# A change to a kernel

A Trainium2 kernel in raw Bass. Each change is traced through the code before it is run; then its result is given, and at the end why.

## The inputs

From the reference program:

~~~python
D_MODEL = 1024
BATCH = 1
SEQ = 512
DEPTH = 2
DEC_BATCH = 8
DEC_SEQ = 1
PAST_LEN = 2048
PAGE_SIZE = 128
N_A_LAYERS = DEPTH // 2
N_B_LAYERS = DEPTH - N_A_LAYERS
GROUP_CH = 16
N_GROUPS = D_MODEL // GROUP_CH
STATE_P = 64
DT_MIN = 0.001
DT_MAX = 0.1
N_HEADS = 16
HEAD_NOPE = 64
HEAD_ROPE = 32
HEAD_V = 64
KV_RANK = 256
Q_RANK = 384
ROPE_BASE = 10000.0
Q_BLOCK = 128
D_FF = 2816
FFN_RES = 0.5
EPS = 1e-6
NEG_BIG = -1e30
kernel_name = "yoco_s5_mla_macaron_step"
~~~

The reference program's inputs, by name, type and shape:

~~~text
x_prompt: float32 [1, 512, 1024]
x_sample: float32 [8, 1, 1024]
state_s5_re: float32 [1, 8, 64, 64]
state_s5_im: float32 [1, 8, 64, 64]
cache_ckv: float32 [160, 128, 256]
cache_kpe: float32 [160, 128, 32]
page_table: int32 [8, 16]
ffn_norm: float32 [2, 2, 1024]
ffn_w_gate: float32 [2, 2, 1024, 2816]
ffn_w_up: float32 [2, 2, 1024, 2816]
ffn_w_down: float32 [2, 2, 2816, 1024]
mix_norm: float32 [2, 1024]
s5_a_re: float32 [1, 64, 64]
s5_a_im: float32 [1, 64, 64]
s5_log_dt: float32 [1, 64]
s5_b_re: float32 [1, 64, 64, 16]
s5_b_im: float32 [1, 64, 64, 16]
s5_c_re: float32 [1, 64, 16, 64]
s5_c_im: float32 [1, 64, 16, 64]
s5_d: float32 [1, 1024]
s5_w_glu_v: float32 [1, 1024, 1024]
s5_w_glu_g: float32 [1, 1024, 1024]
mla_w_dq: float32 [1, 1024, 384]
mla_q_norm: float32 [1, 384]
mla_w_uq: float32 [1, 384, 16, 96]
mla_qn_norm: float32 [1, 64]
mla_qr_norm: float32 [1, 32]
mla_w_o: float32 [1, 1024, 1024]
kv_in_norm: float32 [1024]
kv_w_dkv: float32 [1024, 288]
kv_c_norm: float32 [256]
kv_kpe_norm: float32 [32]
kv_w_uk: float32 [256, 16, 64]
kv_w_uv: float32 [256, 16, 64]
~~~

## The kernel

This version passes the check below. Parts that the changes do not touch are left out, as marked.

~~~python
import math
from contextlib import ExitStack
import numpy as np
import concourse.bass as bass
from concourse import mybir
F32 = mybir.dt.float32
F32R = mybir.dt.float32r
I32 = mybir.dt.int32
BF16 = mybir.dt.bfloat16
ALU = mybir.AluOpType
ACT = mybir.ActivationFunctionType
AX = mybir.AxisListType
P = 128
D = 1024
KD = D // P
SEQ = 512
NB = 8
# ... lines 18 to 24 left out
NG = 64
# ... lines 26 to 29 left out
NBK = 8
SCAN_T = 4
QP = 4
NPAIR = NG // 2
NH = 16
DN = 64
DR = 32
DQ = DN + DR
DV = 64
R = 256
RT = R // P
QR = 384
QT = QR // P
PAST = 2048
# ... lines 44 to 53 stand in the diff
KB = PAST // NQ
NEG = -1e30
G_FFN = [[0, 8], [16, 24]]
G_MIX = [32, 40]
G_KV, G_Q, G_C, G_D, G_QN, G_QR, G_KPE, G_ROWS = 48, 56, 59, 61, 69, 70, 71, 72
C_ID, C_MASK, C_ROT, C_BD = 0, 128, 256, 384
C_COS, C_SIN = 512, 512 + TOK
C_ST = C_SIN + TOK
C_PAR = C_ST + 64
C_IND = C_PAR + 2
# ... lines 64 to 70 stand in the diff
Q_POS = (0, 2, 1, 3)
GROUPS = ((0, 1, 2, 3), (4, 5, 6, 7), (8, 9, 10))
PLAIN = 2
TOGETHER = NF // 2 - PLAIN
O_B11, O_T1, O_T2, O_B21, O_T3, O_B22, O_T4 = range(7)
NQT = 3 * NH // 4
Q_ORDER = [NH // 2 + g for g in range(NH // 4)] + list(range(NH // 2))
NSS = len(S_STEPS)
AFTER_CH = 2 * NPG * (R + DR) - (NQT + 2 * RT) * TOK
XQ = 48
XW = NCH + NB
NB8 = NCH // NBK
W_LAM, W_B, W_BT, W_MU = 1, 2, 3, 4
# ... lines 84 to 89 left out
def constants():
# ... lines 91 to 97 left out
    c[:, C_BD:C_BD + P] = (q[:, None] // 32) == (q[None, :] // 32)
    inv = (np.float32(10000.0) ** (-np.arange(DR // 2, dtype=np.float32) / np.float32(DR // 2))).astype(np.float32)
    pos = np.concatenate([np.arange(SEQ), np.full(NB, PAST)]).astype(np.float32)
    ang = (pos[None, :] * inv[q % (DR // 2)][:, None]).astype(np.float32)
    c[:, C_COS:C_COS + TOK] = np.cos(ang)
    c[:, C_SIN:C_SIN + TOK] = np.sin(ang)
    c[:, C_ST:C_ST + 64] = (q[:, None] % 64) == np.arange(64)[None, :]
    for h in range(2):
        c[:, C_PAR + h] = (q // GC) % 2 == h
    for h in range(2):
        c[:, C_IND + NH - 2 + h] = (q // DN == h) / DN
    for h in range(4):
        c[:, C_INR + NH - 4 + Q_POS[h]] = (q // DR == h) / DR
# ... lines 111 to 116 stand in the diff
    def __init__(self):
        self.nk = []
        self.dmas = []
        self.at = {}
    def add(self, name, nk, dmas=1):
        self.at.setdefault(name, len(self.nk))
        self.nk.append(nk)
        self.dmas.append(dmas)
    def arrived(self, n):
        return 16 * sum(self.dmas[m] for m in range(n % 2, n + 1, 2))
def plan():
    s = Slots()
    for _ in range(2):
# ... lines 130 to 172 left out
        self.before = [max((m for m in range(n) if self.buf[m] == self.buf[n]), default=None) for n in range(self.n)]
# ... lines 174 to 188 left out
class Chain:
    def __init__(self, eng, sem):
        self.eng, self.sem, self.n = eng, sem, 0
    def __call__(self, ins):
        self.n = self.n + 1
        ins.then_inc(self.sem, 1)
        self.eng.wait_ge(self.sem, self.n)
def yoco_step(nc, inp, out):
# ... lines 197 to 201 left out
    ctx = ExitStack()
    with ctx:
        def take(scope, *tensors):
            return [scope.enter_context(nc.sbuf_tensor(*t)) for t in tensors]
        def sem(name):
            return ctx.enter_context(nc.semaphore(name))
        with ExitStack() as s:
            ctcw, = take(s, ("ctcw", [P, 2, KD * TOK], F32))
            ctc = ctcw[:, :, KD * (TOK - SEQ):].rearrange("p r (n j c) -> p r n j c", n=NPAIR, j=L)
        xh, xl = take(ctx, ("xh", [P, KD, TOK], F32R), ("xl", [P, KD, TOK], F32R))
        x, sq, ta, tb, cst, gain, cT, kpT, ones, epsc, epsw, sd, rstd, rstc, rbc = take(
            ctx, ("x", [P, KD, TOK], F32), ("sq", [P, 2, TOK], F32), ("ta", [P, 2, TOK], F32),
            ("tb", [P, 2, TOK], F32), ("cst", [P, C_COLS], F32), ("gain", [P, G_ROWS], F32),
            ("cT", [P, RT, TOK], F32), ("kpT", [P, TOK], F32), ("ones", [P, P], F32), ("epsc", [P, 2], F32),
            ("epsw", [P, HP], F32), ("sd", [P, 2 * QTR], F32), ("rstd", [P, QTR], F32), ("rstc", [P, 2 * QTR], F32), ("rbc", [P, TOK], F32))
        with ExitStack() as s:
            third = take(s, *[(f"third{j}", [P, HF * P], F32R) for j in range(2)])
        raw = take(ctx, *[(f"raw{j}", [P, HF * P], F32) for j in range(2)])
        with ExitStack() as s:
# ... lines 221 to 227 stand in the diff
            xof, = take(s, ("xof", [P, 7, 4, HALF], F32))
        with ExitStack() as s:
            yo, yso = take(s, ("yo", [P, 4, D], F32), ("yso", [NB, D], F32))
        with ExitStack() as s:
            xol, xoh, rw = take(s, ("xol", [P, 7, 4, HALF], F32R), ("xoh", [P, 7, 4, HALF], F32R), ("rw", [P, 2, 4 * D], F32))
        with ExitStack() as s:
            bp, tmpc, lamc = take(s, ("bp", [P, KD, L, 2, NS], F32), ("tmpc", [P, 2, 2, KD * NS], F32),
                                  ("lamc", [P, 2, KD, NS], F32))
            with ExitStack() as a:
                xin, xsin, grow = take(a, ("xin", [P, 4, D], F32), ("xsin", [NB, D], F32),
                                       ("grow", [P, P], F32))
            with ExitStack() as a:
                h0, = take(a, ("h0", [P, 2 * HF, TOK], F32R))
            with ExitStack() as a:
                xsr, sn, ct0, us, usm, last_in, fin, row_tmp = take(
                    a, ("xsr", [P, NPAIR, 2, NBK, NB8], F32), ("sn", [P, 2, NPAIR, NB], F32), ("ct0", [P, 2, KD, P], F32),
                    ("us", [P, KD, NB], F32), ("usm", [P, NG, NB + 1], F32), ("last_in", [P, 2, NPAIR], F32),
                    ("fin", [P, 2, NPAIR], F32), ("row_tmp", [P, 2, SEQ], F32))
                xs = xsr[:, :, :, :, :].rearrange("p n r m b -> p r n m b")
        with ExitStack() as s:
            with ExitStack() as m:
                wsh, = take(m, ("wsh", [P, NG, 2 * NS], F32))
            tsh, yr2, stmp, mu = take(
                s, ("tsh", [P, NG, L, GC], F32), ("yr2", [P, 2, SEQ], F32), ("stmp", [P, 2, 512], F32), ("mu", [P, NBK, 4, NPAIR], F32))
        with ExitStack() as s:
            kpad, ckf, kpf, kw, cko, cks = take(s, ("kpad", [P, 18, TOK], F32), ("ckf", [P, RT, TOK], F32),
                                                ("kpf", [P, TOK], F32), ("kw", [P, RT + 1, TOK], F32),
                                                ("cko", [P, 4, R + DR], F32), ("cks", [NB, R + DR], F32))
        with ExitStack() as s:
            qlat, qpe, snew = take(s, ("qlat", [P, RT, NB, HP], F32), ("qpe", [P, NB, 4, HP], F32),
                                   ("snew", [NB, NB, HP], F32))
            with ExitStack() as m:
                qq, chh, chl, _ = take(m, ("qq", [P, NQT, TOK], F32), ("chh", [P, RT, TOK], F32R),
                                       ("chl", [P, RT, TOK], F32R), ("after_ch", [P, AFTER_CH], F32))
                with ExitStack() as a:
                    cqf, _, cqh, cql, qsq, uk, ukT = take(
                        a, ("cqf", [P, QT, TOK], F32), ("after_cq", [P, 4 * SEQ - QT * TOK], F32), ("cqh", [P, QT, TOK], F32R), ("cql", [P, QT, TOK], F32R),
                        ("qsq", [P, 2, TOK], F32), ("uk", [P, RT, NH * DN], F32), ("ukT", [P, NH // 2, RT, P], F32))
                with ExitStack() as a:
                    qs, kk, vv, pp, pT, maskb, identb, mx, nm, sm, rs = take(
# ... lines 268 to 270 left out
            with ExitStack() as m:
                w4h, w4l = take(m, ("w4h", [P, 2, KD * P], F32R), ("w4l", [P, 2, KD * P], F32R))
            with ExitStack() as m:
                cb0, kb0, cb1, kb1 = take(m, ("cb0", [P, NPG, R], F32), ("kb0", [P, NPG, DR], F32),
                                          ("cb1", [P, NPG, R], F32), ("kb1", [P, NPG, DR], F32))
                cbT, cb2, mb, nmb, lb, ob, mrow, lrow, grow1, nrow, trow, own_s, own_w = take(
                    m, ("cbT", [P, RT, PAST], F32), ("cb2", [P, NPG, R], F32), ("mb", [P, NB], F32), ("nmb", [P, NB], F32),
                    ("lb", [P, NB], F32), ("ob", [P, NB, R], F32),
                    ("mrow", [NB, NQ, HP], F32), ("lrow", [NB, NQ, HP], F32), ("grow1", [NB, HP], F32),
                    ("nrow", [NB, HP], F32), ("trow", [NB, HP], F32), ("own_s", [NB, HP], F32), ("own_w", [NB, NB, HP], F32))
                kb2 = be0[:, :, :].rearrange("p k m -> p (k m)")[:, 0:NPG * DR].rearrange("p (g e) -> p g e", g=NPG)
                cb, kb = [cb0, cb1, cb2], [kb0, kb1, kb2]
        ps = ctx.enter_context(nc.psum_tensor("ps", [P, 8, 512], F32))
# ... lines 284 to 290 left out
        sum_1, sum_2, sum_3 = (be0[:, :, :].rearrange("p k m -> p (k m)"), cT[:, :, :].rearrange("p r t -> p (r t)")[:, 0:D],
                               cst[:, C_COS:C_COS + D])
# ... lines 293 to 299 left out
        s0r = tb[:, 0, 0:2 * NPAIR * NB].rearrange("p (j m) -> p j m", j=4)
        carried = tb[:, 0, 0:2 * NPAIR * NB].rearrange("p (r n b) -> p r n b", r=2, n=NPAIR)
        c0 = cT[:, :, :].rearrange("p r t -> p (r t)")[:, 0:2 * NPAIR * GC].rearrange("p (r n c) -> p r n c", r=2, n=NPAIR)
        be1 = cst[:, C_COS:C_COS + KD * P].rearrange("p (t m) -> p t m", t=KD)
        be = (be0[:, :, :], be1)
        ktc = sq[:, :, :].rearrange("p a t -> p (a t)")[:, 0:KD * P].rearrange("p (t j c) -> p t j c", t=KD, j=L)
        kfree = kpT[:, 0:512]
        s0 = tb[:, 1, 0:2 * NPAIR * NB].rearrange("p (r n b) -> p r n b", r=2, n=NPAIR)
        mu2 = rstc[:, 0:2 * 4 * NPAIR].rearrange("p (k w n) -> p k w n", k=2, w=4)
        xsf = rbc[0:2 * NPAIR, 0:P]
# ... lines 310 to 320 left out
        def place(t, n=8):
            first = 8 * (0, 4, 5, 6, 1, 2, 3, 7)[t]
            return slice(first, first + n)
# ... lines 324 to 336 left out
        uv = cb[2][:, :, :].rearrange("p g r -> p (g r)")[:, 0:RT * NH * DV].rearrange("p (t m) -> p t m", t=RT)
        pb = ta[:, 0, 0:KB]
        pbT = ta[:, 1, 0:NQ * P].rearrange("p (m q) -> p m q", m=NQ)
# ... lines 340 to 342 left out
        ident = cst[:, C_ID:C_ID + P]
        cosT, sinT = cst[:, C_COS:C_COS + TOK], cst[:, C_SIN:C_SIN + TOK]
# ... lines 345 to 347 left out
        c_in, g_in, p_in, g_zero, filled = sem("c_in"), sem("g_in"), sem("p_in"), sem("g_zero"), sem("filled")
# ... lines 349 to 368 left out
        a_k, a_ke, a_v, a_ve, a_mk, a_s, a_m, a_e, a_p, a_t, a_te, a_to, a_o, a_oh, a_ol, a_kp = (sem("att_" + n) for n in (
            "k", "k_sb", "v", "v_sb", "mask", "s", "max", "exp", "p", "tr", "tr_a", "tr_d", "o", "oh", "ol", "kpe"))
        a_qs = [sem("att_qs0"), sem("att_qs1")]
        d_in, d_kin = [sem(f"dec_in{j}") for j in range(3)], [sem(f"pool_in{j}") for j in range(3)]
        d_uv, d_pt, d_t, d_ta, d_td, d_s, d_m, d_e, d_pt2, d_pe, d_o, d_oe, d_rt, d_w, d_we, d_ws, d_wp, d_l, d_fin, d_of, d_oh, d_ol = (
            sem("dec_" + n) for n in ("uv", "pt", "tr", "tr_a", "tr_d", "s", "max", "exp", "p_tr", "p_sb", "o", "o_sb", "rows",
# ... lines 375 to 378 left out
        r_w, r_wsh, r_tap, r_tsh, r_new, s_us = x_in[2], gf_in, c_in, [x_in[4], c_in], g_in, g_tr
# ... lines 380 to 396 left out
        NORM = {"ffn00": 1, "s5": 2, "ffn01": 3, "kv": 4, "ckv": 5, "mla": 6, "ffn11": 7}
# ... lines 398 to 459 left out
        T0, T1_ = slice(0, HALF), slice(HALF, TOK)
# ... lines 461 to 463 left out
        DEC = slice(HP * (NQ - 1), P)
        ROOT_ROWS, ROOT_COLS, DEC_RB, DEC_Q = 2, NH // 4 + 1, 1, NH // 4 + 1
        root_p, root_m = (sd[:, P * j:P * j + P].rearrange("p (t h) -> p t h", t=NQ) for j in range(2))
# ... lines 467 to 469 left out
        def query_cols(par):
            def part(first, width, at_):
                def of_(buf, as_read=False):
                    rows = buf[par][:, 0:QT * 4 * DQ].rearrange("p (k m) -> p k m", k=QT)
                    if as_read:
                        return rows.rearrange("p k (h d) -> p k h d", d=DQ)[:, :, :, first:first + width]
                    return rows[:, :, at_:at_ + 4 * width].rearrange("p k (h d) -> p k h d", d=width)
                return of_
            def rotary(b):
                def of_(buf, as_read=False):
                    rows = buf[par][:, 0:QT * 4 * DQ].rearrange("p (k m) -> p k m", k=QT)
                    if as_read:
                        return rows.rearrange("p k (a b d) -> p k a b d", a=2, b=2)[:, :, :, b, DN:DQ]
# ... lines 483 to 530 stand in the diff
                at_ = (1152, 896, 512, 0)[t]
                return pp[:, h, at_:at_ + w]
            buf, at_ = ((sq, 256), (sq, 0), (tb, 0), (ta, 0))[t]
            return buf[:, h, at_:at_ + w]
        def chunk_scan(own, tt, tmp, hi, done, evacuated, beside=None):
            mid, ahead = hi // 2, 3
            def block(lo, hi, m, b0, b1):
                return xs[:, :, lo:hi, 0, b0 + 1:min(b1 + 1, NB8)] if m == NBK - 1 else xs[:, :, lo:hi, m + 1, b0:b1]
            def advance(lo, hi, dst, src, coef, w):
                n = hi - lo
                both = [tmp[:, i, 0:2 * n * w].rearrange("p (r n b) -> p r n b", r=2, n=n) for i in range(2)]
                for i in range(2):
                    got = tt(both[i], coef[:, 2 * i:2 * i + 2, lo:hi].unsqueeze(3).to_broadcast([P, 2, n, w]),
# ... lines 544 to 550 left out
            own.eng.wait_ge(evacuated, KD // 2)
            for m in range(1, ahead + 1):
                within(0, mid, m)
            own.eng.wait_ge(evacuated, KD)
# ... lines 555 to 568 left out
            for n0 in range(0, hi, QP):
# ... lines 570 to 579 left out
                for r in range(2):
                    part = xs[:, r, n0:n0 + QP, 1:NBK, 1:NB8]
                    got = tt(part, part, both[0][r], ALU.add)
                got.then_inc(done, 1)
                own.eng.wait_ge(done, n0 // QP + 1)
# ... lines 585 to 587 left out
        block = ctx.enter_context(nc.Block())
        @block.sync
        def _(sp):
# ... lines 591 to 598 left out
            def ffn(name):
# ... lines 600 to 604 left out
                def stage1(f, n):
                    load(n, par, gate[:, :, bass.ds(f * P, P)], KD)
                    load(n + 1, 1 - par, up[:, :, bass.ds(f * P, P)], KD)
# ... lines 608 to 630 left out
            def load_seven(name, i):
# ... lines 632 to 638 left out
                if kind[0] == "pair":
                    cols = slice(2 * kind[1] * P, 2 * (kind[1] + 1) * P)
# ... lines 641 to 678 left out
            def tap_rows(half):
                sp.wait_ge(s_x, KD + KD // 2 * (half + 1))
                tiles = slice(KD // 2 * half, KD // 2 * (half + 1))
# ... lines 682 to 695 left out
            with sp.Fori(2, KD) as d:
                load(d * 2 + b, b % 2, gv[:, :, bass.ds(d * P, P)], KD)
                load(d * 2 + (b + 1), (b + 1) % 2, gg[:, :, bass.ds(d * P, P)], KD)
# ... lines 699 to 722 left out
                n, par = PR0 + q, (PR0 + q) % 2
                sp.wait_ge(w_lo, n - 1)
                for o, src in ((0, ukd), (2 * RT, uvd)):
                    sp.dma_start(raw[par][:, o * P:(o + 2 * RT) * P].rearrange("p (t m) -> p t m", t=RT),
                                 src[:, :, 2 * q * P:2 * (q + 1) * P]).then_inc(w_in[par], 16)
            wo = inp["mla_w_o"][0].rearrange("(k p) f -> p k f", p=P)
            load_quad(0)
            load_quad(1)
            def nope_rows(i):
                for h in range(2):
                    sp.dma_start(qs[0:DN, 2 * (i % 2) + h, :], qq[DN * h:DN * h + DN, i, 0:SEQ]).then_inc(a_qs[i % 2], 16)
            def rope_rows(i):
                sp.wait_ge(q_rdy, i // 2 + 1)
# ... lines 736 to 742 stand in the diff
            for j in range(4):
                sp.dma_start(kk[DN:DQ, j, :], kpT[DN:DQ, 0:SEQ]).then_inc(a_kp, 16)
            nope_rows(1)
            rope_rows(0)
            rope_rows(1)
            for i in range(2, NH // 2):
                if i % 2 == 0 and i // 2 + 1 < NH // 4:
                    load_quad(i // 2 + 1)
                elif i % 2 == 0:
                    load(WO0, WO0 % 2, wo[:, :, 0:P], KD)
# ... lines 753 to 762 stand in the diff
                load(WO0 + d, (WO0 + d) % 2, wo[:, :, d * P:d * P + P], KD)
            sp.wait_ge(d_ol, 1)
            load_seven("ffn11", 0)
            for d in range(KD - 2, KD):
                load(WO0 + d, (WO0 + d) % 2, wo[:, :, d * P:d * P + P], KD)
            loads_seven("ffn11", 1)
            for d0, d1 in ((0, 4), (4, 6), (6, 7), (7, 8)):
                sp.wait_ge(y_sb, d1)
                sp.wait_ge(y_sa, YA_0 + d1)
                cols = slice(d0 * P, d1 * P)
                sp.dma_start(out[0][0].rearrange("(t p) d -> p t d", p=P)[:, :, cols], yo[:, :, cols]).then_inc(y_out, 16)
                if d1 in (4, 7):
                    cols = slice(0 if d1 == 4 else 4 * P, d1 * P)
                    sp.dma_start(out[1][:, 0, cols], yso[:, cols]).then_inc(y_out, 16)
                elif d1 == KD:
                    sp.dma_start(out[1][:, 0, cols], yso[:, cols]).then_inc(y_out, 16)
            sp.wait_ge(y_out, 16 * 7)
            sp.wait_ge(k_out, 64)
            sp.wait_ge(s_fo, 96)
        @block.scalar
        def _(act):
            own = Chain(act, ach)
            run = nc.scalar.activation
            act.dma_start(cst[:, 0:P], inp["consts"][:, 0:P]).then_inc(id_in, 16)
# ... lines 787 to 793 stand in the diff
                size = slots.nk[n] * P if width is None else width
                act.wait_ge(w_in[par_], slots.arrived(n))
                if n >= 2:
                    act.wait_ge(w_used, n - 1)
                run(wh[par_][:, 0:size], raw[par_][:, 0:size], ACT.Copy).then_inc(w_hi, 1)
            def his(n, width=None):
                hi(n, n % 2, width)
            def his_q(n):
                act.wait_ge(w_in[n % 2], slots.arrived(n))
                act.wait_ge(w_used, n - 1)
                for part in query_cols(n % 2):
                    last = run(part(wh), part(raw, True), ACT.Copy)
                last.then_inc(w_hi, 1)
            def hi_loop(n0, i, step, size):
                par_ = n0 % 2
                act.wait_ge(w_in[par_], i * (8 * step) + slots.arrived(n0))
# ... lines 810 to 829 left out
            act.dma_start(cst[:, P:C_COS], inp["consts"][:, P:C_COS]).then_inc(c_in, 16)
            act.dma_start(cst[:, C_ST:C_COLS], inp["consts"][:, C_ST:C_COLS]).then_inc(c_in, 16)
            act.dma_start(cst[0:NG, C_COS:C_COS + D], inp["consts"][0:NG, C_GRP:C_ALL]).then_inc(c_in, 16)
# ... lines 833 to 858 left out
            def seven(name):
# ... lines 860 to 953 left out
                if name == "ffn10":
                    act.wait_ge(z_lo, Z["lo"] + sv.start[group[-1]] + 6)
                    act.dma_start(cst[:, C_COS:C_ST], inp["consts"][:, C_COS:C_ST]).then_inc(t_in, 16)
# ... lines 957 to 1039 left out
            run(xsr[:, :, :, 0, 0:1], ident[:, 0:2 * NPAIR].rearrange("p (n r o) -> p n r o", r=2, o=1), ACT.Copy, scale=0.0)
# ... lines 1041 to 1052 left out
            for h in range(2):
                rows = slice(NS * h, NS * h + NS)
# ... lines 1055 to 1058 left out
            new_ps = ps[:, 0:2, 0:NPAIR * (NB + 1)].rearrange("p r (n b) -> p r n b", b=NB + 1)
# ... lines 1060 to 1101 left out
            run(xsf, ps[0:2 * NPAIR, FIN_BANK, P:2 * P], ACT.Copy).then_inc(s_fe, 1)
            act.wait_ge(s_fe, 2)
            for r in range(2):
                act.dma_start(out[2 + r][0, 0].rearrange("(n h) p -> n (h p)", h=2), xsf[NPAIR * r:NPAIR * r + NPAIR, :]).then_inc(s_fo, 16)
            act.dma_start(cst[:, C_COS:C_ST], inp["consts"][:, C_COS:C_ST]).then_inc(t_in, 16)
# ... lines 1107 to 1174 left out
            def keys(i):
                act.wait_ge(a_k, i + 1)
                for h in range(2):
                    last = run(kk[0:DN, 2 * (i % 2) + h, :], ps[DN * h:DN * h + DN, i if i < 2 else 7, :], ACT.Copy)
                last.then_inc(a_ke, 1)
            keys(0)
            keys(1)
            run(identb[:, :], ident, ACT.Copy)
            run(maskb[:, :], cst[:, C_MASK:C_MASK + P], ACT.Copy).then_inc(a_mk, 1)
# ... lines 1184 to 1214 left out
            def turned(b, q):
                act.wait_ge(d_t, b * 9 + q + 1)
# ... lines 1217 to 1223 left out
            for i in range(NH // 2):
# ... lines 1225 to 1234 left out
                if i + 2 < NH // 2:
                    keys(i + 2)
# ... lines 1237 to 1248 left out
            for b in range(NB):
                if b + 1 < NB:
                    turned(b + 1, 0)
                else:
                    act.wait_ge(d_o, NB - 1)
                    for j in range(2):
                        act.wait_ge(w_in[(WO0 + j) % 2], slots.arrived(WO0 + 2 + j))
# ... lines 1256 to 1263 left out
                act.wait_ge(d_o, b + 1)
# ... lines 1265 to 1269 left out
            run(lat_rows, ps[:, 5, :].rearrange("p (g l) -> p g l", g=NB // NQ), ACT.Copy).then_inc(d_le, 1)
            act.wait_ge(d_of, 1)
            run(xh[:, :, SEQ:TOK], of[:, :, :], ACT.Copy).then_inc(d_oh, 1)
            for d in range(KD):
                if d < 2:
                    n = WO0 + 4 + d
                    act.wait_ge(w_in[n % 2], slots.arrived(n))
# ... lines 1277 to 1289 left out
        def _(dve):
# ... lines 1291 to 1301 left out
            def los_q(n):
                dve.wait_ge(w_hi, n + 1)
                for part in query_cols(n % 2):
                    last = tt(part(wl), part(raw, True), part(wh), ALU.subtract)
# ... lines 1306 to 1370 left out
            def seven(name):
# ... lines 1372 to 1438 left out
                for c, group in enumerate(GROUPS):
                    apart = c == LAST and name in NEXT
                    for p in group:
                        n0, r = sv.start[p], rounds(p)
                        g, u = gbuf(p), ubufs(p)
                        if p < PLAIN:
                            for f in (2 * p, 2 * p + 1):
                                for mat in range(2):
# ... lines 1447 to 1454 left out
                                    if name == "ffn10" and n == 0:
                                        rms(NORM["ckv"], rstc, 2 * QTR)
# ... lines 1457 to 1550 left out
            def kv_norm():
                dve.wait_ge(rb_rdy, NORM["ckv"])
# ... lines 1553 to 1602 left out
            def lambda_columns():
                dve.wait_ge(s_e, 2)
                for w in range(3):
                    for h in range(2):
                        for c, r, sign in ((0, 0, 1.0), (1, 1, 1.0), (2, 1, -1.0), (3, 0, 1.0)):
                            first = (2 * w + r) * NG + h
                            if w < 2 or c < 2:
                                last = ts(lst[NS * h:NS * h + NS, w, c, :], ps[0:NS, 6, first:first + NG - 1:2], sign, None, ALU.mult)
# ... lines 1611 to 1639 left out
            def power_products(j):
# ... lines 1641 to 1646 left out
                re, im = (lst[:, 0, i, :].unsqueeze(2).to_broadcast([P, NPAIR, GC]) for i in range(2))
# ... lines 1648 to 1662 left out
            own(V.tensor_reduce(same, cst[:, C_ST:C_ST + NS].rearrange("p (k c) -> p c k", c=GC), AX.X, ALU.add))
# ... lines 1664 to 1691 left out
            def new_low(part):
                dve.wait_ge(s_q6, part + 1)
                tiles = (slice(0, 4), slice(4, 6), slice(6, KD))[part]
# ... lines 1695 to 1702 left out
            chunk_scan(own, tt, stmp, NPAIR, s_sc, s_xe, first_tiles)
# ... lines 1704 to 1792 left out
            def values(q, part):
                if part and q != 1:
                    dve.wait_ge(w_used, PR0 + q + 1)
                else:
                    dve.wait_ge(a_v, (1, 2 + part, 4, 5)[q])
                if q >= 2:
                    dve.wait_ge(a_o, 2 * q - 2)
                bank = (part, 7 - part, 7, 7)[q]
                copy(vv[:, q % 2, 2 * part:2 * part + 2, :], ps[:, bank, :].rearrange("p (t m) -> p t m", t=2)).then_inc(a_ve, 1)
# ... lines 1802 to 1845 left out
            def weighted(i):
                dve.wait_ge(a_oh, i + 1)
                tt(xl[:, i, 0:SEQ], ps[:, 6, :], xh[:, i, 0:SEQ], ALU.subtract).then_inc(a_ol, 1)
# ... lines 1849 to 1853 left out
            def turned(b, q):
                dve.wait_ge(d_t, b * 9 + q + 1)
# ... lines 1856 to 1894 left out
            for b in range(NB):
# ... lines 1896 to 1904 left out
                if b >= 1:
                    dve.wait_ge(d_o, b)
                copy(pbT[:, :, :], ps[:, 4, :].rearrange("p (m q) -> p m q", m=NQ)).then_inc(d_pe, 1)
# ... lines 1908 to 1916 left out
            copy(mrow[:, :, :], ps[0:NB, 7, 0:P].rearrange("p (q h) -> p q h", q=NQ))
            own(copy(lrow[:, :, :], ps[0:NB, 7, P:2 * P].rearrange("p (q h) -> p q h", q=NQ)))
# ... lines 1919 to 1921 left out
            tt(mrow[:, :, :], mrow[:, :, :], grow1[:, :].unsqueeze(1).to_broadcast([NB, NQ, HP]), ALU.subtract).then_inc(d_w, 1)
# ... lines 1923 to 1928 left out
            tt(mrow[:, :, :], mrow[:, :, :], grow1[:, :].unsqueeze(1).to_broadcast([NB, NQ, HP]), ALU.mult)
            tt(own_w[:, :, :], nrow[:, :].unsqueeze(1).to_broadcast([NB, NB, HP]), eye, ALU.mult).then_inc(d_ws, 1)
            dve.wait_ge(d_wp, 1)
            tt(wsel[:, :, :], cst[:, C_S32:C_S32 + HP].unsqueeze(1).to_broadcast([P, NB, HP]),
# ... lines 1933 to 1972 left out
        def _(pe):
# ... lines 1974 to 1994 left out
            def sums(tick, par_, first, bank=4, rows=P, src=sq):
                pe.wait_ge(sq_rdy, tick + 1)
                for j in range(NQ):
# ... lines 1998 to 2000 left out
            def spread(cuts, bank, src, off=0):
                for j, a, e, n, c in cuts:
                    got = mm(ps[:, bank + n, c:c + e - a], cst[:, C_E4 + j:C_E4 + j + 1].to_broadcast([P, P]),
# ... lines 2004 to 2031 left out
            def dense(name, n, bank, k, src, first, last):
                h_, l_ = src
                cols = slice(k * P, k * P + P)
# ... lines 2035 to 2040 left out
            def seven(name):
# ... lines 2042 to 2053 left out
                def seventh(p, j, mat, bank, first):
                    n = sv.start[p] + j
                    for k in range(4):
                        cols = slice((4 * mat + k) * P, (4 * mat + k + 1) * P)
# ... lines 2058 to 2159 left out
            def kv_spread():
                pe.wait_ge(rstd_rdy, NORM["ckv"])
                spread(HALVES, 6, rstc)
                spread(HALVES, 4, rstc, QTR).then_inc(rb_rdy, 1)
            def kv_rotate():
                pe.wait_ge(k_n, 1)
                for half in range(2):
                    got = mm(ps[:, 4 + half, 0:HALF], cst[:, C_ROT:C_ROT + P], kw[:, 0, half * HALF:half * HALF + HALF], start=True, stop=True)
# ... lines 2168 to 2178 left out
            def ffn_first():
# ... lines 2180 to 2192 left out
                pe.wait_ge(c_in, 48)
# ... lines 2194 to 2248 left out
            def param_rows():
                pe.wait_ge(s_w, W_LAM)
                pe.wait_ge(f_g, 1)
                for src, b_ in ((lam, 4), (fac, 6)):
                    for t in range(KD):
                        c = t % 4 * P
                        got = mm(ps[:, b_ + t // 4, c:c + P], cst[0:NG, C_COS + P * t:C_COS + P * t + P], src,
                                 start=True, stop=True, skip_group_check=True)
                got.then_inc(s_e, 1)
            def b_rows():
                pe.wait_ge(s_w, W_B)
                pe.wait_ge(s_z, 1)
                for r in range(2):
                    for t in range(KD):
                        mm(ps[:, 4 + r, t * NS:t * NS + NS], be[r][:, t, :], cst[:, C_ST:C_ST + NS],
# ... lines 2264 to 2278 left out
            def tap_products(t):
# ... lines 2280 to 2284 left out
                for r in range(2):
                    for q in range(QP):
                        cols, n = slice(32 * q, 32 * q + 32), QP * t + q
                        mm(ps[cols, t // 4, c:c + GC], be[r][:, t, cols], c0[:, r, n, :],
                           start=r == 0, stop=r == 1, skip_group_check=True)
                for r in range(2):
                    for q in range(QP):
                        cols, n = slice(32 * q, 32 * q + 32), QP * t + q
# ... lines 2293 to 2314 left out
            def sample_inputs(t):
                if t == 0:
# ... lines 2317 to 2320 left out
                    for r in range(2):
                        mm(ps[:, r, 0:NPAIR * (NB + 1)].rearrange("p (n b) -> p n b", b=NB + 1)[:, :, 0:NB], ident, carried[:, r, :, :],
# ... lines 2323 to 2344 left out
            def states_of(s):
                pe.wait_ge(s_sc, 2 * s + 2)
                bank = y_bank(s)
                for r in range(2):
                    for q in range(QP):
                        for h, e in ((0, 0), (1, 1), (0, 1), (1, 0)):
                            rows, n = slice(NS * h, NS * h + NS), QP * (2 * s + e) + q
# ... lines 2352 to 2374 left out
            def sample():
                pe.wait_ge(s_xe, KD + 1)
                pe.wait_ge(s_kd, 2)
                for t in range(KD):
                    for r in range(2):
                        for q in range(QP):
                            cols = slice(32 * q, 32 * q + 32)
# ... lines 2382 to 2414 left out
            turn(ps[0:2 * NPAIR, FIN_BANK, P:2 * P], fin[:, :, :].rearrange("p r n -> p (r n)")).then_inc(s_fp, 1)
# ... lines 2416 to 2438 left out
            def latent_squares(k):
# ... lines 2440 to 2442 left out
                for bank in (4, 5):
                    for t in range(NQ):
                        n = P + NB * (t == NQ - 1)
# ... lines 2446 to 2465 left out
            def mean_squares(i):
# ... lines 2467 to 2469 left out
                for t in range(NQ):
                    n = P + NB * (t == NQ - 1)
                    got = mm(ps[HP * t:HP * t + HP, bank, 0:n], cst[:, at_:at_ + HP], qsq[:, i % 2, t * P:t * P + n],
                             start=False, stop=i == (NQT - 3 if m == 2 else NQT - 1), skip_group_check=True)
                got.then_inc(q_ss, 1)
            def rotated(g):
# ... lines 2476 to 2478 left out
                for half in range(2):
                    got = mm(ps[:, 6 + half, 0:HALF], cst[:, C_ROT:C_ROT + P], qq[:, NH // 2 + g, half * HALF:half * HALF + HALF],
# ... lines 2481 to 2505 left out
            def keys(i):
                q, par_ = i // 2, (PR0 + i // 2) % 2
                pe.wait_ge(w_lo, PR0 + q + 1)
                if i == 0:
                    pe.wait_ge(k_cl, RT)
                if i >= 2:
                    pe.wait_ge(a_ke, i)
                    pe.wait_ge(a_ve, 3 if i == 2 else i)
                for r in range(RT):
                    for m, (w, c) in enumerate(terms):
                        at_ = 2 * r * P + (i % 2) * P
                        got = mm(ps[:, i if i < 2 else 7, :], w[par_][:, at_:at_ + P], c[:, r, 0:SEQ],
                                 start=r == 0 and m == 0, stop=r == RT - 1 and m == 2)
                got.then_inc(a_k, 1)
            def values(q, part):
# ... lines 2521 to 2524 left out
                else:
                    pe.wait_ge(a_ke, 2 * q + 1 + (part if q else 1))
                bank = (part, 7 - part, 7, 7)[q]
                for t in range(2):
                    rows = slice((2 * part + t) * P, (2 * part + t + 1) * P)
# ... lines 2530 to 2534 left out
                    if part == 1 and t == 1 and q != 1:
# ... lines 2536 to 2538 left out
            def scores(i, n):
                t = S_STEPS[n]
                step, b = i * NSS + n, 2 * (n % 2)
                if n == 0:
                    pe.wait_ge(a_ke, i + 1)
                    pe.wait_ge(a_qs[i % 2], 64 * (i // 2 + 1))
                if step == 0:
                    pe.wait_ge(a_ve, 2)
# ... lines 2547 to 2573 left out
            def weighted(i):
                pe.wait_ge(a_te, 3 * (i + 1))
                pe.wait_ge(a_to, 3 * (i + 1))
                pe.wait_ge(a_ve, 2 * (i // 2) + 2 if i else 4)
                if i >= 1:
                    pe.wait_ge(a_ol, i)
# ... lines 2580 to 2587 left out
            def spread_roots(n):
                for t in range(NQ):
# ... lines 2590 to 2594 left out
            def decode_roots():
# ... lines 2596 to 2598 left out
                for i in range(NQT):
                    w, r0, at_ = (DN, 2 * i, 2 * NB) if i < NH // 2 else (DR, 4 * (i - NH // 2), 3 * NB)
                    for h in range(P // w):
                        row = HP * (NQ - 1) + r0 + (h if w == DN else Q_POS[h])
# ... lines 2603 to 2621 left out
            keys(0)
            keys(1)
# ... lines 2624 to 2626 left out
            turn(ps[:, 7, 0:P], rstc[:, 0:P]).then_inc(q_rot, 1)
            spread_roots(1)
            values(0, 0)
            spread_roots(2)
            spread_roots(3)
            pe.wait_ge(q_rdy, 2)
            latent_queries()
            values(0, 1)
            new_scores()
            for n in range(NSS):
                scores(0, n)
                if n % 2:
                    values(1, n // 2)
# ... lines 2640 to 2647 stand in the diff
                for s in range(4):
                    if q < 8:
                        src = cb[j][:, 4 * (q % 4) + s, (q // 4) * P:(q // 4) * P + P]
                    else:
                        src = kb[j][:, 4 * s:4 * s + 4, :].rearrange("p g e -> p (g e)")
                    got = turn(ps[:, (0, 1, 7)[n % 3], s * P:s * P + P], src)
                got.then_inc(d_t, 1)
            for i in range(NH // 2):
                more = i + 1 < NH // 2
                if more:
                    scores(i + 1, 0)
                if i >= 1:
                    weighted(i - 1)
# ... lines 2661 to 2664 left out
                if i + 2 < NH // 2:
                    keys(i + 2)
# ... lines 2667 to 2695 left out
            for b in range(NB):
# ... lines 2697 to 2701 left out
                for r in range(RT):
                    for c in range(NQ):
                        mm(ps[HP * c:HP * c + HP, 2 + j, :], qlat[:, r, b, :], cbT[:, r, KB * c:KB * c + KB],
                           start=r == 0, stop=False, skip_group_check=True)
                for s_ in range(4):
                    for c in range(NQ):
# ... lines 2708 to 2713 left out
                if b == NB - 1:
                    pe.wait_ge(a_ol, NH // 2)
# ... lines 2716 to 2719 left out
                for m in range(NQ):
# ... lines 2721 to 2732 left out
                elif b == 1:
                    pe.wait_ge(a_ol, NH // 2)
                for m in range(NQ):
                    for c in range(NQ):
                        got = mm(ps[HP * c:HP * c + HP, 5 + j, 0:R], pbT[:, m, HP * c:HP * c + HP], cb[b % 3][:, 4 * c + m, :],
                                 start=m == 0, stop=m == NQ - 1, skip_group_check=True)
                got.then_inc(d_o, 1)
# ... lines 2740 to 2747 left out
            for g in range(NB // NQ):
                for c in range(NQ):
                    got = mm(ps[HP * c:HP * c + HP, 5, g * R:g * R + R], wsel[:, NQ * g + c, :], ob[:, NQ * g + c, :],
# ... lines 2751 to 2754 left out
            for r in range(RT):
                for g in range(NB // NQ):
# ... lines 2757 to 2778 left out
        def _(pool):
            own = Chain(pool, gch)
            G = nc.gpsimd
            G.memset(grow[:, :], 0.0).then_inc(g_zero, 1)
            G.memset(ones[:, :], 1.0).then_inc(filled, 1)
            G.memset(epsc[:, 0:1], EPS).then_inc(filled, 1)
            pool.wait_ge(g_zero, 1)
            rows = [(0, 32, inp["ffn_norm"].rearrange("l s (k p) -> (l s k) p", p=P)),
                    (32, 16, inp["mix_norm"].rearrange("l (k p) -> (l k) p", p=P)),
                    (G_KV, 8, inp["kv_in_norm"].rearrange("(k p) -> k p", p=P)),
                    (G_Q, QT, inp["mla_q_norm"][0].rearrange("(k p) -> k p", p=P)),
                    (G_C, RT, inp["kv_c_norm"].rearrange("(k p) -> k p", p=P)),
                    (G_D, KD, inp["s5_d"][0].rearrange("(k p) -> k p", p=P))]
            for r0, n, src in rows:
                pool.dma_start(grow[r0:r0 + n, :], src).then_inc(g_in if r0 else gf_in, 16)
            for j in range(2):
                pool.dma_start(grow[G_QN:G_QN + 1, j * DN:j * DN + DN], inp["mla_qn_norm"]).then_inc(g_in, 16)
            for j in range(4):
# ... lines 2797 to 2802 stand in the diff
            pool.wait_ge(pa, 2)
            pool.wait_ge(pd, 2)
            own(T(lam_r, prm(5), prm(19), ALU.mult))
            own(T(lam_i, prm(5), prm(18), ALU.mult))
            own(T(prm(12), lam_r, ones[0:NG, 0:NS], ALU.subtract))
            own(T(prm(13), prm(12), prm(0), ALU.mult))
            own(T(prm(14), lam_i, prm(1), ALU.mult))
            own(T(prm(15), prm(13), prm(14), ALU.add))
            own(T(prm(16), lam_i, prm(0), ALU.mult))
            own(T(prm(20), prm(12), prm(1), ALU.mult))
            own(T(prm(21), prm(16), prm(20), ALU.subtract))
            own(T(fac_r, prm(15), prm(7), ALU.mult))
            own(T(fac_i, prm(21), prm(7), ALU.mult))
# ... lines 2816 to 2829 left out
            for r in range(2):
                last = G.memset(be[r], 0.0)
            own(last)
            pool.wait_ge(s_in, 64)
            for r in range(2):
                for h in range(2):
                    rows = slice(NS * h, NS * h + NS)
                    last = G.tensor_copy(be[r][rows].rearrange("p t (q h c) -> p t q h c", q=QP, h=2)[:, :, :, h, :],
# ... lines 2838 to 2842 left out
            fs = [lst[:, 2, r, :].rearrange("p (t q) -> p t q", q=QP).unsqueeze(3).to_broadcast([P, KD, QP, 32]) for r in range(2)]
# ... lines 2844 to 2852 left out
            own(G.tensor_copy(mu[:, 0, :, :], lst[:, 1, :, :]))
            m = 1
            while m < NBK:
                t0, t1 = (kfree[:, 256 * i:256 * i + m * 2 * NPAIR].rearrange("p (k r n) -> p k r n", k=m, r=2) for i in range(2))
                T(t0, mu[:, 0:m, 0:1, :].to_broadcast([P, m, 2, NPAIR]), mu[:, m - 1:m, 0:2, :].to_broadcast([P, m, 2, NPAIR]), ALU.mult)
                own(T(t1, mu[:, 0:m, 1:2, :].to_broadcast([P, m, 2, NPAIR]), mu[:, m - 1:m, 2:4, :].to_broadcast([P, m, 2, NPAIR]), ALU.mult))
                own(T(mu[:, m:2 * m, 0:2, :], t0, t1, ALU.add))
                G.tensor_scalar(mu[:, m:2 * m, 2, :], mu[:, m:2 * m, 1, :], -1.0, None, ALU.mult)
                last = G.tensor_copy(mu[:, m:2 * m, 3, :], mu[:, m:2 * m, 0, :])
                m = 2 * m
                own(last)
            for k in range(2):
                src = mu2[:, 0] if k else mu[:, NBK - 1]
                t0, t1 = (kfree[:, 256 * i:256 * i + 2 * NPAIR].rearrange("p (r n) -> p r n", r=2) for i in range(2))
                T(t0, src[:, 0:1, :].to_broadcast([P, 2, NPAIR]), src[:, 0:2, :], ALU.mult)
                own(T(t1, src[:, 1:2, :].to_broadcast([P, 2, NPAIR]), src[:, 2:4, :], ALU.mult))
                own(T(mu2[:, k, 0:2, :], t0, t1, ALU.add))
                G.tensor_scalar(mu2[:, k, 2, :], mu2[:, k, 1, :], -1.0, None, ALU.mult)
                last = G.tensor_copy(mu2[:, k, 3, :], mu2[:, k, 0, :])
# ... lines 2872 to 2875 left out
            own(G.memset(kfree[:, 0:(L - 1) * GC], 0.0))
# ... lines 2877 to 2882 left out
            half = kfree[:, 0:512].rearrange("p (r n b) -> p r n b", r=2, n=NPAIR)
            for i, dst in enumerate((carried, half)):
                for r in range(2):
                    last = T(dst[:, r], lst[:, 0, 2 * i + r, :].unsqueeze(2).to_broadcast([P, NPAIR, NB]), s0[:, i, :, :], ALU.mult)
# ... lines 2887 to 2891 left out
            for t, n in ((0, 1), (1, 3), (4, 3), (7, 1)):
                last = G.tensor_copy(usm[:, 8 * t:8 * (t + n), NB], ush[:, place(t, 8 * n), NCH - 1])
# ... lines 2894 to 2896 left out
            pool.wait_ge(s_sc, KD)
            t0, t1 = (kfree[:, 64 * i:64 * i + 64].rearrange("p (r n) -> p r n", r=2) for i in range(2))
            for i, dst in enumerate((t0, t1)):
                last = T(dst, mu[:, 0, 2 * i:2 * i + 2, :], xs[:, i, :, NBK - 1, NB8 - 1].unsqueeze(1).to_broadcast([P, 2, NPAIR]), ALU.mult)
            own(last)
            own(T(t0, t0, t1, ALU.add))
            T(fin[:, :, :], t0, last_in[:, :, :], ALU.add).then_inc(s_sn, 1)
            pool.wait_ge(k_oe, 1)
            pool.dma_start(out[6][0].rearrange("(t p) r -> p t r", p=P), cko[:, :, 0:R]).then_inc(k_out, 16)
            pool.dma_start(out[7][0].rearrange("(t p) r -> p t r", p=P), cko[:, :, R:R + DR]).then_inc(k_out, 16)
            pool.dma_start(out[8][:, 0, :], cks[:, 0:R]).then_inc(k_out, 16)
            pool.dma_start(out[9][:, 0, :], cks[:, R:R + DR]).then_inc(k_out, 16)
# ... lines 2909 to 2918 stand in the diff
       "mla_w_dq", "mla_q_norm", "mla_w_uq", "mla_qn_norm", "mla_qr_norm", "mla_w_o",
       "kv_in_norm", "kv_w_dkv", "kv_c_norm", "kv_kpe_norm", "kv_w_uk", "kv_w_uv"]
OUTS = [(1, SEQ, D), (NB, 1, D), (1, 1, NG, NS), (1, 1, NG, NS), (1, NB, NG, NS), (1, NB, NG, NS),
        (1, SEQ, R), (1, SEQ, DR), (NB, 1, R), (NB, 1, DR)]
def kernel(**inputs):
    import concourse.bacc as bacc
    from concourse.bass_utils import run_bass_kernel_spmd
    nc = bacc.Bacc("TRN2", target_bir_lowering=False, num_devices=1)
    arrays = {name: np.ascontiguousarray(inputs[name]) for name in INS}
    arrays["consts"] = constants()
    inp = {name: nc.dram_tensor(name, a.shape, mybir.dt.from_np(a.dtype), kind="ExternalInput").ap()
           for name, a in arrays.items()}
# ... lines 2931 to 2934 left out
~~~

## The check

Each version is built for the chip and then run in the instruction-level simulator with its race detector on. The run must end, and the outputs must be finite and agree with the reference within bounds. A version can fail by a data race, a semaphore race, a deadlock, NaN or inf, wrong values, a read of memory that it has not written, or a refusal by the build. The simulator fills memory that was never written with NaN and refuses most reads of bytes that still belong to an earlier tile. The race detector takes semaphore waits and drains, with what follows from them, as order. Queue order serves between TensorE's matmuls and transposes, except in the row-tile case below; on another engine it does not order a compute instruction's write after an earlier compute instruction's read, whatever the distance. It also counts as data races, when nothing orders them, two engines on one PSUM bank and 32-partition quadrant, reads included; two matmuls from different row tiles of one tiling mode into one bank and quadrant; and two Pool instructions in which different Q7 cores both read or both write the same 16 partitions, the cores being counted from each operand's start partition. A wait on an engine's compute instruction covers its earlier compute instructions. Most reads of SBUF or PSUM bytes last written under another tensor's name are refused, padding included.

## Change 1, to the kernel above

~~~diff
--- before.py
+++ after.py
@@ -44,10 +44,8 @@
 PAGE = 128
 NPG = PAST // PAGE
 NPOOL = 160
-SP_PG = 9
-N_SP, N_POOL = 2 * SP_PG - 1, 2 * (NPG - SP_PG) + 1
-AHEAD = 5
-LAST_EARLY = 5
+SLOT = PAST // P
+SUBS = PAGE // SLOT
 SCALE = float(DQ) ** -0.5
 HP = 32
 NQ = P // HP
@@ -64,7 +62,8 @@
 C_INR = C_IND + HP + 2 * (NH // 2 - 1)
 C_S32 = C_INR + HP + 4 * (NH // 4 - 1)
 C_E4 = C_S32 + HP
-C_COLS = C_E4 + NQ
+C_SUB = C_E4 + NQ
+C_COLS = C_SUB + 1
 C_GRP, C_ALL = C_COLS, C_COLS + D
 S_STEPS = (3, 2, 1, 0)
 T_STEPS = ((0, (0,)), (512, (1,)), (896, (2, 3)))
@@ -111,6 +110,7 @@
     c[:, C_S32:C_S32 + HP] = q[:, None] % HP == np.arange(HP)[None, :]
     for j in range(NQ):
         c[HP * j, C_E4 + j] = 1.0
+    c[:, C_SUB] = q % SUBS
     c[:NG, C_GRP:C_ALL] = np.arange(NG)[:, None] == np.arange(D)[None, :] // GC
     return c
 class Slots:
@@ -221,7 +221,7 @@
             _, ush = take(s, ("before_ush", [P, 512], F32), ("ush", [P, NG, NCH], F32))
         wh = take(ctx, *[(f"wh{j}", [P, HF * P], F32R) for j in range(2)])
         wl = take(ctx, *[(f"wl{j}", [P, HF * P], F32R) for j in range(2)])
-        be0, lst, pt = take(ctx, ("be0", [P, KD, P], F32), ("lst", [P, 3, 4, NPAIR], F32), ("pt", [1, NB * NPG], I32))
+        be0, lst, pt, slot_row = take(ctx, ("be0", [P, KD, P], F32), ("lst", [P, 3, 4, NPAIR], F32), ("pt", [P, NB], I32), ("slot_row", [P, NB], I32))
         with ExitStack() as s:
             hh, hl = take(s, ("hh", [P, NF, TOK], F32R), ("hl", [P, NF, TOK], F32R))
         with ExitStack() as s:
@@ -483,48 +483,6 @@
                     return rows[:, :, 4 * DN + 2 * b * DR:4 * DN + 2 * (b + 1) * DR].rearrange("p k (a d) -> p k a d", a=2)
                 return of_
             return part(0, DN, 0), rotary(0), rotary(1)
-        def page_loader(eng, arrived, ckv, kpe):
-            every = sorted(set(ckv) | set(kpe))
-            numbers = {}
-            def number(b, part=slice(None)):
-                if b < NB:
-                    for g in every[part]:
-                        numbers.setdefault(b, {})[g] = eng.value_load(pt[0:1, b * NPG + g:b * NPG + g + 1], min_val=0, max_val=NPOOL - 1)
-            eng.wait_ge(d_pt, 16)
-            def keys(b):
-                j = b % 3
-                if b >= 3:
-                    eng.wait_ge(d_t, 9 * (b - 2))
-                for g in kpe:
-                    eng.dma_start(kb[j][:, g, :], inp["cache_kpe"][bass.ds(numbers[b][g], 1)].rearrange("a p r -> p (a r)")).then_inc(arrived[j], 16)
-            def pages(b):
-                j = b % 3
-                if b == 0:
-                    eng.wait_ge(a_qs[0], 64 * (NH // 4))
-                    eng.wait_ge(a_qs[1], 64 * (NH // 4))
-                elif b == 1:
-                    eng.wait_ge(a_ve, NH // 2)
-                elif b == 2:
-                    eng.wait_ge(a_ol, NH // 2)
-                else:
-                    eng.wait_ge(d_o, b - 2)
-                for g in ckv:
-                    eng.dma_start(cb[j][:, g, :], inp["cache_ckv"][bass.ds(numbers[b][g], 1)].rearrange("a p r -> p (a r)")).then_inc(arrived[j], 16)
-            def caches():
-                for b in range(NB):
-                    pages(b)
-                    if b < 2:
-                        keys(b)
-                    if b == 1:
-                        keys(2)
-                        number(AHEAD)
-                        number(AHEAD + 1)
-                        number(AHEAD + 2, slice(0, LAST_EARLY))
-                    if 2 <= b < NB - 1:
-                        keys(b + 1)
-                    if b == 2:
-                        number(AHEAD + 2, slice(LAST_EARLY, None))
-            return number, caches
         def prob(i, h, t):
             w = P * (t + 1)
             if i % 2:
@@ -736,7 +694,6 @@
                 for h in range(2):
                     r0 = DN * h + DR * (i % 2)
                     sp.dma_start(qs[DN:DQ, 2 * (i % 2) + h, :], qq[r0:r0 + DR, NH // 2 + i // 2, 0:SEQ]).then_inc(a_qs[i % 2], 16)
-            number, caches = page_loader(sp, d_in, range(SP_PG), range(SP_PG - 1))
             sp.wait_ge(q_ev, NQT)
             nope_rows(0)
             sp.wait_ge(q_ss, NQT)
@@ -753,10 +710,7 @@
                 sp.wait_ge(a_s, (i - 1) * NSS)
                 nope_rows(i)
                 rope_rows(i)
-                if i - 2 < AHEAD:
-                    number(i - 2)
             load(WO0 + 1, (WO0 + 1) % 2, wo[:, :, P:2 * P], KD)
-            caches()
             sp.wait_ge(d_o, NB - 2)
             sp.dma_start(uv[:, :, :], uvd).then_inc(d_uv, 16)
             for d in range(2, KD - 2):
@@ -787,7 +741,6 @@
             for r, nm_ in enumerate(("re", "im")):
                 act.dma_start(prm(r), inp[f"s5_a_{nm_}"][0]).then_inc(p_in, 16)
             act.dma_start(prm(2)[:, 0:1], inp["s5_log_dt"][0].rearrange("(g a) -> g a", a=1)).then_inc(p_in, 16)
-            act.dma_start(pt[:, :], inp["page_table"].rearrange("b (g a) -> a (b g)", a=1)).then_inc(d_pt, 16)
             def hi(n, par_, width=None):
                 if isinstance(n, int) and n >= total:
                     return
@@ -2640,8 +2593,8 @@
             def turned(b, q):
                 j, n = b % 3, b * 9 + q
                 if q == 0:
-                    pe.wait_ge(d_in[j], (b // 3 + 1) * 16 * N_SP)
-                    pe.wait_ge(d_kin[j], (b // 3 + 1) * 16 * N_POOL)
+                    pe.wait_ge(d_in[j], (b // 3 + 1) * 16)
+                    pe.wait_ge(d_kin[j], (b // 3 + 1) * 16)
                 if n >= 3:
                     b0, q0 = divmod(n - 3, 9)
                     pe.wait_ge(d_td if q0 % 2 else d_ta, (4 if q0 % 2 else 5) * b0 + q0 // 2 + 1)
@@ -2797,6 +2750,8 @@
                 pool.dma_start(grow[G_QR:G_QR + 1, j * DR:j * DR + DR], inp["mla_qr_norm"]).then_inc(g_in, 16)
                 pool.dma_start(grow[G_KPE:G_KPE + 1, j * DR:j * DR + DR],
                               inp["kv_kpe_norm"].rearrange("(a p) -> a p", a=1)).then_inc(g_in, 16)
+            for c in range(SUBS):
+                pool.dma_start(pt[c:P:SUBS, :], inp["page_table"].rearrange("b g -> g b"), allow_slow_non_contiguous=True).then_inc(d_pt, 16)
             G.memset(epsc[:, 1:2], EPS * EPS).then_inc(filled, 1)
             G.memset(epsw[:, :], EPS / QR).then_inc(filled, 1)
             T = G.tensor_tensor
@@ -2909,10 +2864,38 @@
             pool.wait_ge(x_upd, UPD["ffn10"] + KD)
             G.memset(qlat[:, :, :, :], 0.0)
             G.memset(qpe[:, :, :, :], 0.0).then_inc(m_zero, 1)
-            number, caches = page_loader(pool, d_kin, range(SP_PG, NPG), range(SP_PG - 1, NPG))
-            for b in range(AHEAD):
-                number(b)
-            caches()
+            pool.wait_ge(d_pt, 16 * SUBS)
+            pool.wait_ge(c_in, 48)
+            own(G.tensor_scalar(slot_row[:, :], pt[:, :], float(SUBS), cst[:, C_SUB:C_SUB + 1], ALU.mult, ALU.add))
+            def rows_of(b):
+                return bass.IndirectOffsetOnAxis(ap=slot_row[:, b:b + 1], axis=0)
+            def keys(b):
+                j = b % 3
+                if b >= 3:
+                    pool.wait_ge(d_t, 9 * (b - 2))
+                pool.indirect_dma_start(kb[j][:, :, :].rearrange("p s e -> p (s e)"), None,
+                                        inp["cache_kpe"].rearrange("n (u s) e -> (n u) (s e)", s=SLOT), rows_of(b)).then_inc(d_kin[j], 16)
+            def pages(b):
+                j = b % 3
+                if b == 0:
+                    pool.wait_ge(a_qs[0], 64 * (NH // 4))
+                    pool.wait_ge(a_qs[1], 64 * (NH // 4))
+                elif b == 1:
+                    pool.wait_ge(a_ve, NH // 2)
+                elif b == 2:
+                    pool.wait_ge(a_ol, NH // 2)
+                else:
+                    pool.wait_ge(d_o, b - 2)
+                pool.indirect_dma_start(cb[j][:, :, :].rearrange("p s r -> p (s r)"), None,
+                                        inp["cache_ckv"].rearrange("n (u s) r -> (n u) (s r)", s=SLOT), rows_of(b)).then_inc(d_in[j], 16)
+            for b in range(NB):
+                pages(b)
+                if b < 2:
+                    keys(b)
+                if b == 1:
+                    keys(2)
+                if 2 <= b < NB - 1:
+                    keys(b + 1)
 INS = ["x_prompt", "x_sample", "state_s5_re", "state_s5_im", "cache_ckv", "cache_kpe", "page_table",
        "ffn_norm", "ffn_w_gate", "ffn_w_up", "ffn_w_down", "mix_norm",
        "s5_a_re", "s5_a_im", "s5_log_dt", "s5_b_re", "s5_b_im", "s5_c_re", "s5_c_im", "s5_d", "s5_w_glu_v", "s5_w_glu_g",
~~~

### Trace

1. Hunks in order.
 - Constants: SP_PG, N_SP, N_POOL, AHEAD and LAST_EARLY go. SLOT = 2048 // 128 = 16 and SUBS = 128 // 16 = 8 come.
 - C_SUB is a new column of `cst`; C_COLS, C_GRP and C_ALL move by one.
 - `constants()` fills C_SUB with q % 8.
 - `pt` becomes [P, 8] I32, and `slot_row` [P, 8] I32 is new.
 - `page_loader` goes, with its register loads and its waits on d_pt, d_t, a_qs, a_ve, a_ol and d_o.
 - SP loses its page loads; ACT loses the `pt` DMA.
 - PE `turned` waits for 16 per round on d_in[j] and d_kin[j].
 - Pool issues eight `pt` DMAs, one `tensor_scalar`, and 16 indirect DMAs into cb[j] and kb[j].

2. Constants. C_ST = 512 + 2*520 = 1552. Writes to `cst[:, C_COS:C_COS + D]` and `be1` cover columns 512 to 1535, and the reload `cst[:, C_COS:C_ST]` ends at 1551, so neither reaches C_SUB. The column arrives through `cst[:, C_ST:C_COLS]`, one of three DMAs on c_in. The array's allocation in `constants()` is left out; the printed write to `C_GRP:C_ALL` uses the moved names.

3. Space. `pt` took 512 bytes per partition; the two new tensors take 64 and `cst` grows by 4. Total use falls. Do shifted scopes break an overlay? The scope of `ush` starts at the same point as `wh`: with L = 8 and NCH = 64, padding plus `ush` is 2048 + 16384 = 18432 bytes, while wh and wl take 4 * 11 * 512 = 22528. It stops short of `pt`. Scopes opened after `slot_row` all move together.

4. Filling `pt`. `pt[c:P:SUBS, :]` for c = 0 names partitions 0, 8, ..., 120; for c = 7, 7, 15, ..., 127. The source "b g -> g b" is [16, 8], so the shapes agree. Partition p gets page_table[b, p // 8], and the eight DMAs cover all 128 partitions once. The source's last dim is strided, costing one descriptor per element, only 128 each; `allow_slow_non_contiguous=True` is given. Each adds 16 to d_pt, and `pool.wait_ge(d_pt, 16 * SUBS)` waits for the whole 128, so an intermediate count cannot satisfy it. No other wait on d_pt is printed.

5. `slot_row = pt * 8 + q % 8`. The operands are I32 in, an fp32 immediate, an F32 [P, 1] scalar and I32 out, all in SBUF, as Pool requires. The largest value is 159*8 + 7 = 1279, exact in fp32. Are all inputs ready? d_pt covers `pt`, and `pool.wait_ge(c_in, 48)` covers the column. c_in is reused for r_tap and r_tsh; could one of those meet the 48 instead? PE already waits for 48 in `ffn_first`, and Pool reaches its wait after `x_upd` of ffn10, past the S5 part that uses the taps. Those increments lie behind it. The exact issue lines for the reuse are left out. `own(...)` waits for the instruction before any indirect DMA reads offsets, which also answers Pool's lack of ordering between its cores.

6. The gather. cache_kpe viewed "n (u s) e -> (n u) (s e)" is 1280 rows of 512; cache_ckv is 1280 rows of 4096. The merge is contiguous, since u steps 16 tokens and eight of them fill a page. For p = 0 the row is 8*page0; p = 7 gives 8*page0 + 7; p = 127 gives 8*page15 + 7. Destinations are [128, 512] and [128, 4096], matching kb and cb because NPG = SLOT = 16. The kb2 view lies in be0's first 512 columns and flattens contiguously. The Trainium skill's DMA page puts indirect DMAs on the GpSimd queue, which is where these are.

7. Token order. Before, cb[p, g] held token 128*g + p; now cb[p, s] holds 16*p + s. Does that alter values? `turned` transposes cb slots and kb slots by the same slot index, scores land at column 128*s + p for both, and the weighted sum uses `cb[b % 3][:, 4 * c + m, :]` with `pbT` of the same columns. The cached rotary keys take the same permutation. Softmax and sum over the past do not depend on order, and the new token enters apart through `snew`. The reference's result survives, up to rounding order.

8. Waits lost with SP. SP used to write slots 0 to 8 of cb, now Pool does. cb0 and kb0 overlay the first 4608 elements of `qq`; cb1 takes 4608 to 8703, the rest of `qq` (6240) with chh and chl. Does Pool know everything SP knew? `pages(0)` waits for a_qs[0] and a_qs[1] at 256: four DMAs of 16 per i, four i per parity, so every row copy is done. The last of them was issued after SP passed `sp.wait_ge(a_s, (i - 1) * NSS)` with i = 7, value 24, plus q_ev, q_ss and q_rdy, so Pool inherits all of it. Only `load(WO0 + 1, ...)` came between that and SP's `caches()`; its waits concern raw buffers. PE's decode reads of `qq` stand before `scores(0, n)`, thus before a_s reaches 24.

9. cb1: a_ve at 8, as before; by then keys and values have consumed chh and chl. kb1 starts at 8704, in after_ch. cb2: a_ol at 8. kb2's first half in be0 passes from SP to Pool, still after `pages(1)`.

10. Reuse, by hand. b = 0: pages, keys. b = 1: pages, keys(1), keys(2). b = 2: pages, then keys(3) waits d_t 9, when turned(0) has finished with kb0. b = 3: pages waits d_o 1, when batch 0 has finished with cb0. b = 6: pages waits d_o 4, keys(7) waits d_t 45. b = 7: pages waits d_o 5; no keys follow. Every slot is free when written.

11. Counts. d_in[0] gets 16 at b = 0, 3, 6; PE awaits 16, 32, 48. d_in[2] serves b = 2 and 5: 16, 32. d_kin is the same. Can two in-flight DMAs share one semaphore? pages(3) follows d_o 1, after PE's wait for the first 16; keys(3) follows d_t 9, likewise. They cannot.

12. pages(3) needs d_o 1, for which PE may first run turned(1), whose data was issued earlier. pages(7) needs d_o 5, for batches 0 to 4, while the loads for turned(5) and turned(6) have been issued by then. No cycle appears, and the order matches the former `caches()`.

13. SP afterward: `sp.wait_ge(d_o, NB - 2)` = 6 before the `uv` DMA into cb[2]. Batch 5 is its last page user, and PE's d_in wait precedes d_o 6, so Pool's write and PE's reads are both ordered.

14. Weighing. No step leaves a fault. The riskiest new access is the gather into `cb0`, over `qq`'s old bytes, closed by the waits of `pages(0)` for `a_qs[0]` and `a_qs[1]` at `64 * (NH // 4)`; the offset read is closed by `own(...)`. What remains uncertain is builder acceptance of the strided `pt` write and the indirect form. The version is expected to pass.

Verdict before the run: it passes the check (chance of passing: 86 in 100).

### Result

The version passed the check. It also gave the right result on a Trainium2 chip.

## Why change 1 passed

A near version was refused by the build:

~~~text
ValueError: Your last dimension for page_table ap.ap=[[1, 16], [16, 8]] isn't contiguous! This results in O(n) DMAs for 1 element each. Fix or silence with `dma_start(..., allow_slow_non_contiguous=True)` or `with nc.allow_non_contiguous_dma(reason=...)`, which add [1, 1] padding
  line 2915, in kernel: yoco_step(nc, inp, out)
  line 2731, in yoco_step: @block.gpsimd
  line 2754, in _: pool.dma_start(pt[c:P:SUBS, :], inp["page_table"].rearrange("b g -> g b")).then_inc(d_pt, 16)
~~~

From that version to this one:

~~~diff
--- before.py
+++ after.py
@@ -2752,5 +2752,5 @@
                               inp["kv_kpe_norm"].rearrange("(a p) -> a p", a=1)).then_inc(g_in, 16)
             for c in range(SUBS):
-                pool.dma_start(pt[c:P:SUBS, :], inp["page_table"].rearrange("b g -> g b")).then_inc(d_pt, 16)
+                pool.dma_start(pt[c:P:SUBS, :], inp["page_table"].rearrange("b g -> g b"), allow_slow_non_contiguous=True).then_inc(d_pt, 16)
             G.memset(epsc[:, 1:2], EPS * EPS).then_inc(filled, 1)
             G.memset(epsw[:, :], EPS / QR).then_inc(filled, 1)
~~~

The build could most easily have stopped at the new page-table load. `inp["page_table"].rearrange("b g -> g b")` has the access pattern `[[1, 16], [16, 8]]`: its last dimension steps 16 elements, so each element is its own transfer. The near version issued this DMA without a flag, and the builder raised `ValueError: Your last dimension for page_table ... isn't contiguous!`. The only difference is `allow_slow_non_contiguous=True`, which the message itself names as one way to silence the check. The rule comes from the message; the Trainium skill's DMA page only says that a strided last dim lowers to one descriptor per element.

At run time the riskiest place is the gather into bytes that `qq` held. Pool's `pages(0)` waits for `a_qs[0]` and `a_qs[1]` at `64 * (NH // 4)` = 256 each, the full count of the row copies out of `qq`. The offsets are safe because `pool.wait_ge(d_pt, 16 * SUBS)` takes all 128 increments and `own(...)` waits for `slot_row` before a DMA reads it. The token order changes alike in `cb` and `kb`, so scores and weighted rows still match.

The trace in hindsight. The forecast was right. Step 4 met the deciding line, noting the strided source and the flag; steps 7, 8 and 10 close the run-time risks. Step 3 holds: the 18432 bytes end inside the 22528 of `wh` and `wl`, and `be0` and `lst`, which it does not name, lie between `wl` and `pt` as further room. Step 8's a_qs count recounts: four DMAs per i, four i per parity, 4 * 4 * 16 = 256. Step 5 rested on left-out lines for the reuse of `c_in`, and step 2 for the allocation in `constants()`. The pass settles, in the simulator, both doubts of step 14: the builder accepts the strided `pt` load and the indirect form. The chip run also gave the right result.

To carry over. When a DMA is rewritten to read a transposed DRAM view, check whether its last dimension is contiguous and, if not, that the call carries the builder's explicit permission; then check that a load moved to another queue keeps the waits guarding the bytes it overwrites.
